# A change to a kernel

A Trainium2 kernel in raw Bass. Each change is traced through the code before it is run; then its result is given, and at the end why.

## The inputs

From the reference program:

~~~python
D_MODEL = 1024
BATCH = 1
SEQ = 512
DEPTH = 2
N_META = 16
CHUNK = 128
Q_BLOCK = 128
CONV_W = 256
CONV_K = 3
RET_HEADS = 4
RET_DK = 64
RET_DV = 64
MLA_HEADS = 8
MLA_NOPE = 64
MLA_ROPE = 32
MLA_V = 64
MLA_QK = MLA_NOPE + MLA_ROPE
Q_LORA = 256
KV_LORA = 128
MIX_OUT = CONV_W + RET_HEADS * RET_DV + MLA_HEADS * MLA_V
D_FF = 4 * D_MODEL
ROPE_BASE = 10000.0
NORM_EPS = 1e-6
IN_SIZES = (CONV_W, CONV_W, CONV_W,
            RET_HEADS * RET_DK, RET_HEADS * RET_DK, RET_HEADS * RET_DV, RET_HEADS * RET_DV,
            Q_LORA, KV_LORA, MLA_ROPE)
D_IN = sum(IN_SIZES)
kernel_name = "hymba_conv_retention_mla_hybrid"
_drawn_inputs = setup_inputs
def setup_inputs(seed: int = 0) -> dict:
    key = jax.random.key(seed)
    ks = jax.random.split(key, 16)
    nrm = jax.random.normal
    def gain(k, shape):
        return 1.0 + 0.02 * nrm(k, shape, jnp.float32)
    return {
        "x": nrm(ks[0], (BATCH, SEQ, D_MODEL), jnp.float32),
        "meta_tokens": nrm(ks[1], (N_META, D_MODEL), jnp.float32),
        "attn_norm_g": gain(ks[2], (DEPTH, D_MODEL)),
        "w_in": nrm(ks[3], (DEPTH, D_MODEL, D_IN), jnp.float32) * D_MODEL ** -0.5,
        "conv_w": nrm(ks[4], (DEPTH, CONV_K, CONV_W), jnp.float32) * CONV_K ** -0.5,
        "ret_gn_g": gain(ks[5], (DEPTH, RET_HEADS, RET_DV)),
        "q_norm_g": gain(ks[6], (DEPTH, Q_LORA)),
        "w_uq": nrm(ks[7], (DEPTH, Q_LORA, MLA_HEADS * MLA_QK), jnp.float32) * Q_LORA ** -0.5,
        "kv_norm_g": gain(ks[8], (DEPTH, KV_LORA)),
        "w_ukv": nrm(ks[9], (DEPTH, KV_LORA, MLA_HEADS * (MLA_NOPE + MLA_V)), jnp.float32) * KV_LORA ** -0.5,
        "q_head_norm_g": gain(ks[10], (DEPTH, MLA_QK)),
        "k_head_norm_g": gain(ks[11], (DEPTH, MLA_QK)),
        "w_out": nrm(ks[12], (DEPTH, MIX_OUT, D_MODEL), jnp.float32) * MIX_OUT ** -0.5,
        "mlp_norm_g": gain(ks[13], (DEPTH, D_MODEL)),
        "w_mlp_in": nrm(ks[14], (DEPTH, D_MODEL, D_FF), jnp.float32) * D_MODEL ** -0.5,
        "w_mlp_out": nrm(ks[15], (DEPTH, D_FF, D_MODEL), jnp.float32) * D_FF ** -0.5,
    }
def setup_inputs(seed=0):
    import zlib
    import numpy as np
    out = dict(_drawn_inputs(seed))
    spreads = {}
    factors = {'ret_gn_g': 7.842,
     'q_norm_g': 8.0,
     'kv_norm_g': 8.0,
     'q_head_norm_g': 8.0,
     'k_head_norm_g': 8.0}
    for name, (base, spread) in spreads.items():
        noise = np.random.default_rng([zlib.crc32(name.encode()), seed]).standard_normal(out[name].shape)
        drawn = base * np.exp(spread * noise) if base else spread * noise
        out[name] = __import__('jax').numpy.asarray(drawn.astype(out[name].dtype))
    for name, factor in factors.items():
        out[name] = (out[name] * factor).astype(out[name].dtype)
    return out
~~~

## The kernel

This version passes the check below. Parts that the changes do not touch are left out, as marked.

~~~python
from contextlib import ExitStack
import concourse.bass as bass
from concourse import mybir
F32 = mybir.dt.float32
F32R = mybir.dt.float32r
BF16 = mybir.dt.bfloat16
ALU = mybir.AluOpType
ACT = mybir.ActivationFunctionType
AX = mybir.AxisListType.X
P = 128
DEPTH, D, SEQ, META = 2, 1024, 512, 16
T = META + SEQ
TH = T // 2
KT = D // P
EPS = 1e-6
CONV_W = 256
RH, RD = 4, 64
NH, NOPE, ROPE, DV = 8, 64, 32, 64
QK = NOPE + ROPE
HG = NH // 2
Q_LORA, KV_LORA = 256, 128
DFF = 4 * D
FG = 1024
NGRP = DFF // FG
NT = 5
OFF_B, OFF_C, OFF_H = 0, 256, 512
OFF_RQ, OFF_RK, OFF_RV, OFF_RG = 768, 1024, 1280, 1536
OFF_CQ, OFF_CKV = 1792, 2048
D_IN = 2208
TA = [(0, META)] + [(META + P * i, P) for i in range(NT - 1)]
TB = [(P * i, min(P, T - P * i)) for i in range(NT)]
N_IN, N_OUT = 18, 8
PRE_TILES = N_IN + N_OUT
GT = 16
L_TILES = PRE_TILES + GT * NGRP
PRE_HALVES = 32
L_HALVES = PRE_HALVES + GT * NGRP
PRE_BLOCKS = PRE_HALVES // 2
L_BLOCKS = L_HALVES // 2
WS = 4
SS = 2
HALVES = ([("T", n) for n in range(6)] + [("U", 0), ("U", 1)] + [("T", 6), ("T", 7)] + [("U", 2), ("U", 3)]
          + [("T", 8), ("T", 9)] + [("U", 4), ("U", 5)] + [("T", n) for n in range(10, PRE_TILES)])
TILE_HALF = {n: i for i, (kind, n) in enumerate(HALVES) if kind == "T"}
MLA_HALF = {n: i for i, (kind, n) in enumerate(HALVES) if kind == "U"}
SLOT = {}
for _n in range(PRE_TILES):
    SLOT[TILE_HALF[_n]] = _n % 4 if _n < 4 or _n >= 18 - 2 else _n % 2
for _n in range(18, PRE_TILES):
    SLOT[TILE_HALF[_n]] = (_n - 18) % 4
SLOT[TILE_HALF[16]], SLOT[TILE_HALF[17]] = 2, 3
for _n in range(6):
    SLOT[MLA_HALF[_n]] = 2 + _n % 2
LOADS = {0: [4], 1: [5], 2: [6], 3: [7], 4: [8], 5: [9], 6: [10, 11, 12], 7: [13], 8: [14, 15, 16], 9: [17],
         10: [18], 11: [19], 12: [20], 13: [21, 22, 23], 14: [24], 15: [25], 16: [26], 17: [27],
         18: [28], 19: [29], 20: [30], 21: [31]}
FREED = {4: ("T", 0), 5: ("T", 1), 6: ("T", 2), 7: ("T", 3), 8: ("T", 4), 9: ("T", 5), 10: ("U", 4), 11: ("U", 4),
         12: ("T", 6), 13: ("T", 7), 14: ("U", 9), 15: ("U", 9), 16: ("T", 8), 17: ("T", 9), 18: ("T", 10),
         19: ("T", 11), 20: ("T", 12), 21: ("T", 13), 22: ("U", 14), 23: ("U", 19), 24: ("T", 14), 25: ("T", 15),
         26: ("T", 16), 27: ("T", 17), 28: ("T", 18), 29: ("T", 19), 30: ("T", 20), 31: ("T", 21)}
GAPS = {5: [], 6: [], 7: [], 8: [], 9: [], 10: [], 11: [], 12: [], 13: []}
_u = 0
_t = 0
for _gap, _cnt in zip(range(5, 14), [3, 2, 3, 2, 3, 2, 3, 2, 0]):
    GAPS[_gap] = [("tr", _t + _i) for _i in range(_u - _t)]
    _t = _u
    GAPS[_gap] += [("u", _u + _i) for _i in range(_cnt)]
    _u += _cnt
AUX_SEQ = [x for g in range(5, 14) for x in GAPS[g]]
AUX_BANK = {x: 4 + i % 4 for i, x in enumerate(AUX_SEQ)}
AUX_PREV = {x: (AUX_SEQ[i - 4] if i >= 4 else None) for i, x in enumerate(AUX_SEQ)}
CONSTS = {}
_c = 0
for _name, _w in (("ident", P), ("perm", P), ("ones", P), ("keep", P), ("rope_c", T), ("rope_s", T),
                  ("tok_c", NT * ROPE), ("tok_s", NT * ROPE), ("g_out", NT * RH), ("g_in", NT * RH),
                  ("eps", 1), ("eps_q", 1)):
    CONSTS[_name] = (_c, _w)
    _c += _w
N_CONST = _c
PARAMS = {}
# ... lines 81 to 85 left out
N_PARAM = _c
NEG = -1e30
def trunk(nc, x, meta, consts, maskneg, params, w_in, w_uq, w_ukv, w_out, w_mlp_in, w_mlp_out, out):
    with ExitStack() as ctx:
        at = [nc.sbuf_base + (-nc.sbuf_base) % 32]
        def own(name, shape, dt=F32):
            size = 4 if dt != BF16 else 2
            for s in shape[1:]:
                size *= s
            off = at[0]
            at[0] += size + (-size) % 32
            return nc.alloc_sbuf_tensor_at(name, shape, dt, offset=off), off
        def over(name, shape, off, dt=F32):
            return nc.alloc_sbuf_tensor_at(name, shape, dt, offset=off)
        def sem(name):
            return ctx.enter_context(nc.semaphore(name))
# ... lines 102 to 105 left out
        yh, yreg = own("yh", [P, KT, T], F32R)
        yl, _ = own("yl", [P, KT, T], F32R)
        stage, _ = own("stage", [P, SS, 2048])
# ... lines 109 to 112 left out
        V, _ = own("V", [P, NT, NH * DV])
# ... lines 114 to 119 left out
        sq0, sqreg = own("sq0", [P, T])
        tmp, tmpreg = own("tmp", [P, T])
        rstd, _ = own("rstd", [P, T])
        gate, _ = own("gate", [P, 2, T])
        raw, _ = own("raw", [P, 2, T])
# ... lines 125 to 138 left out
        cacc = [over("ca0", [P, T], lo + 2 * TB4), over("ca1", [P, T], lo + 3 * TB4)]
# ... lines 140 to 143 left out
        def over_h(name, shape):
            size = 4
            for s in shape[1:]:
                size *= s
            t = over(name, shape, hoff[0])
            hoff[0] += size + (-size) % 32
            assert hoff[0] <= hreg + 2 * KT * TB4
            return t
        SC_OFF = [0, 528, 928, 1200, 1344]
# ... lines 153 to 167 left out
        ps = ctx.enter_context(nc.psum_tensor("ps", [P, 8, 512], F32))
        psf = ps[:, :, :].rearrange("p b c -> p (b c)")
        def C(name, rows=P):
            o, w = CONSTS[name]
            return con[0:rows, o:o + w]
        def PAR(name, i=0, rows=P):
            o, _ = PARAMS[name]
            return par[0:rows, o + i:o + i + 1]
        def pair(b):
            return ps[:, b:b + 2, 0:TH]
        def two(ap):
            return ap.rearrange("p (a b) -> p a b", a=2)
        ident = C("ident")
        lat_sq = [sq0, tmp, acc]
        con_in = sem("con_in")
        settled = sem("settled")
        x_in = sem("x_in")
        par_in = sem("par_in")
        stage_in = [sem(f"stage_in{i}") for i in range(SS)]
        setup = sem("setup")
        w_hi = sem("w_hi")
        w_lo = sem("w_lo")
        t_done = sem("t_done")
        t_read = sem("t_read")
# ... lines 192 to 205 left out
        rq_new, rp_done, rp_read = sem("rq_new"), sem("rp_done"), sem("rp_read")
        rv_tr, rv_read = sem("rv_tr"), sem("rv_read")
        gz_new, gate_new = sem("gz_new"), sem("gate_new")
        yc_new, yc_hi, yc_lo = sem("yc_new"), sem("yc_hi"), sem("yc_lo")
# ... lines 210 to 216 left out
        def settle(eng):
            eng.sem_inc(settled, 1)
        def tile_no(l, n):
            return (l + 1) * L_TILES + n + 1
        def half_no(l, i):
            return l * L_HALVES + i + 1
        W_PRIME = 2
        def grp(l, g, n, per=GT):
            return l * 0 + (l * NGRP + g) * per + n + 1
        block = ctx.enter_context(nc.Block())
        @block.sync
        def _(sp):
# ... lines 229 to 232 left out
            sp.dma_start(xin[:, :, :], x[0].rearrange("(t p) d -> p t d", p=P)).then_inc(x_in, 16)
            def load(l, j, dst, src):
                sp.wait_ge(w_lo, W_PRIME + l * L_HALVES + 2 * (j - 1))
                settle(sp)
                sp.dma_start(dst, src).then_inc(stage_in[j % SS], 16)
            def slab(j, w=256):
                return stage[:, j % SS, 0:KT * w].rearrange("p (k n) -> p k n", k=KT)
            with sp.Fori(0, DEPTH) as l:
                def win(col, w=256):
                    return w_in[l, :, col:col + w].rearrange("(k p) n -> p k n", p=P)
                def uq(c):
                    return w_uq[l, :, c * HG * QK:(c + 1) * HG * QK].rearrange("(k p) n -> p k n", p=P)
                load(l, 0, slab(0), win(OFF_CQ))
                load(l, 1, slab(1, 160), win(OFF_CKV, 160))
                load(l, 2, slab(2), win(OFF_RQ))
                load(l, 3, stage[:, 1, 0:2 * HG * QK].rearrange("p (k n) -> p k n", k=2), uq(0))
                load(l, 4, slab(4), win(OFF_RK))
                load(l, 5, stage[:, 1, 0:2 * HG * QK].rearrange("p (k n) -> p k n", k=2), uq(1))
                load(l, 6, slab(6), win(OFF_RV))
                load(l, 7, stage[:, 1, 0:1024], w_ukv[l])
                for j, col in ((8, OFF_RG), (9, OFF_C), (10, OFF_H), (11, OFF_B)):
                    load(l, j, slab(j), win(col))
                for c in range(4):
                    load(l, 12 + c, slab(12 + c),
                         w_out[l, :, c * 256:(c + 1) * 256].rearrange("(k p) n -> p k n", p=P))
                def group(g):
                    for c in range(4):
                        sp.wait_ge(w_lo, W_PRIME + l * L_HALVES + PRE_HALVES + g * GT + 2 * (c - 1))
                        settle(sp)
                        sp.dma_start(slab(c), w_mlp_in[l, :, bass.ds(g * FG + c * 256, 256)]
                                     .rearrange("(k p) n -> p k n", p=P)).then_inc(stage_in[c % SS], 16)
                    for c in range(4):
                        sp.wait_ge(w_lo, W_PRIME + l * L_HALVES + PRE_HALVES + g * GT + 2 * (c + 3))
                        settle(sp)
                        sp.dma_start(slab(c), w_mlp_out[l, bass.ds(g * FG, FG), c * 256:(c + 1) * 256]
                                     .rearrange("(k p) n -> p k n", p=P)).then_inc(stage_in[c % SS], 16)
                group(0)
# ... lines 270 to 280 left out
        def _(pe):
# ... lines 282 to 293 left out
            def gemm(no, half, slot, rh, rl, ready, cols=P, rows=KT):
                b = 2 * ((no % 2))
                first = True
                for k in range(rows):
                    if ready:
                        ready(k)
                    for w, r in ((wh, rh), (wh, rl), (wl, rh)):
                        for c in range(2):
                            last = mm(ps[:, b + c, 0:TH], w[:, slot, k * P:(k + 1) * P],
                                      r[:, k, c * TH:(c + 1) * TH],
                                      start=(k == 0 and w is wh and r is rh), stop=(k == rows - 1 and w is wl))
                return last
            def tile(l, n, rh, rl, ready=None):
                pe.wait_ge(w_lo, W_PRIME + half_no(l, TILE_HALF[n]))
                pe.wait_ge(t_read, tile_no(l, n - 2))
                gemm(n, TILE_HALF[n], SLOT[TILE_HALF[n]], rh, rl, ready).then_inc(t_done, 1)
            def mean_square(first_bank):
                for c in range(2):
                    last = mm(ps[:, first_bank + c, 0:TH], C("ones"), acc[:, c * TH:(c + 1) * TH],
                              start=True, stop=True)
                last.then_inc(ms_done, 1)
            def group(l, g, kind):
                for m in range(GT):
                    pe.wait_ge(w_lo, W_PRIME + l * L_HALVES + PRE_HALVES + g * GT + m + 1)
                    pe.wait_ge(t_read, (l + 1) * L_TILES + PRE_TILES + g * GT + m - 1)
                    if m < 8:
                        def ready(k):
                            if kind == "first" and m == 0:
                                pe.wait_ge(xm_lo, l * KT + k + 1)
# ... lines 323 to 326 left out
                    else:
                        def ready(k):
                            if m == 8:
                                pe.wait_ge(s_lo, (l * NGRP + g) * 8 + k + 1)
                        gemm(m, None, m % WS, yh, yl, ready).then_inc(t_done, 1)
            with pe.Fori(0, DEPTH) as l:
                def aux_free(item):
                    prev = AUX_PREV[item]
                    if prev is not None:
                        kind, i = prev
                        pe.wait_ge(u_read if kind == "u" else tr_read, l * 20 + i + 1)
                def unit(u):
                    b = AUX_BANK[("u", u)]
                    aux_free(("u", u))
                    c, tt = u // NT % 2, u % NT
                    t0 = TA[tt][0]
                    if u < 10:
                        if u == 0:
                            pe.wait_ge(lat_lo, l * 3 + 2)
                        if tt == 0:
                            pe.wait_ge(w_lo, W_PRIME + half_no(l, MLA_HALF[2 * c + 1]))
                        for k in range(2):
                            s = SLOT[MLA_HALF[2 * c + k]]
                            for a, w in ((ch, wh), (cl, wh), (ch, wl)):
                                last = mm(ps[:, b, 0:HG * QK], a[:, k, t0:t0 + P], w[:, s, 0:HG * QK],
                                          start=(k == 0 and a is ch and w is wh), stop=(k == 1 and w is wl))
                    else:
                        if u == 10:
                            pe.wait_ge(lat_lo, l * 3 + 3)
                        if tt == 0:
                            pe.wait_ge(w_lo, W_PRIME + half_no(l, MLA_HALF[4 + c]))
                        s = SLOT[MLA_HALF[4 + c]]
                        for a, w in ((ch, wh), (cl, wh), (ch, wl)):
                            last = mm(ps[:, b, :], a[:, 2, t0:t0 + P], w[:, s, 0:512],
                                      start=(a is ch and w is wh), stop=(w is wl))
                    last.then_inc(u_done, 1)
                def unit_transpose(u):
                    b = AUX_BANK[("tr", u)]
                    aux_free(("tr", u))
                    R = TA[u % NT][1]
                    pe.wait_ge(u_tok, l * 20 + u + 1)
                    settle(pe)
                    for h in range(HG):
                        last = nc.tensor.transpose(ps[0:QK, b, h * P:h * P + R],
                                                   qn[0:R, u % 3, h * QK:(h + 1) * QK], ident[0:R, 0:R])
                    last.then_inc(tr_done, 1)
                def gap(n):
                    for kind, i in GAPS.get(n, []):
                        (unit if kind == "u" else unit_transpose)(i)
                def swap_halves(i):
                    b = 4 + 2 * (i % 2)
                    pe.wait_ge(rq_new, l * 4 + i + 1)
                    if i >= 2:
                        pe.wait_ge(rp_read, l * 4 + i - 1)
                    for c in range(2):
                        last = mm(ps[:, b + c, 0:TH], C("perm"), rqk[:, i, c * TH:(c + 1) * TH],
                                  start=True, stop=True)
                    last.then_inc(rp_done, 1)
                for n in range(N_IN):
                    def ready(k):
                        if n == 0:
                            pe.wait_ge(xa_lo, l * KT + k + 1)
# ... lines 389 to 406 left out
                        pe.wait_ge(raw_new, l * 4 + 4)
                        settle(pe)
                        for tt, (t0, R) in enumerate(TA):
                            last = nc.tensor.transpose(ps[0:R, 6, tt * ROPE:(tt + 1) * ROPE],
                                                       krT[96:P, t0:t0 + R], ident[96:P, 96:P])
                        last.then_inc(kr_tr, 1)
                        pe.wait_ge(lat_std, l * 2 + 2)
                        pe.wait_ge(kr_read, l + 1)
                    gap(n)
                    if n == 13:
                        pe.wait_ge(tr_read, l * 20 + 20)
                        swap_halves(0)
                        swap_halves(1)
                    if n == 14:
                        swap_halves(2)
                        swap_halves(3)
                    if n == 15:
                        pe.wait_ge(gz_new, l * 4 + 2)
                        pe.wait_ge(rp_read, l * 4 + 4)
                        for it, (t0, R) in enumerate(TB):
                            for f in range(2):
                                o = (it % 2) * 256 + f * P
                                last = nc.tensor.transpose(ps[0:R, 4 + it // 2, o:o + P],
                                                           raw[:, f, t0:t0 + R], ident)
                        last.then_inc(rv_tr, 1)
                def ret_scores(h):
# ... lines 433 to 453 left out
                def ret_sum(h):
                    pe.wait_ge(rs_mask, l * 4 + h + 1)
                    if h == 0:
                        pe.wait_ge(t_read, tile_no(l, N_IN - 1))
                    for it, (i0, R) in enumerate(TB):
                        for jt in range(it + 1):
                            j0, K = TB[jt]
                            o = SC_OFF[jt] + i0 - j0
                            last = mm(ps[0:R, it // 2, (it % 2) * 256 + h * RD:(it % 2) * 256 + (h + 1) * RD],
                                      sc[0:K, h % 2, o:o + R], vtok[0:K, jt, h * RD:(h + 1) * RD],
                                      start=(jt == 0), stop=(jt == it))
                    last.then_inc(ro_done, 1)
# ... lines 466 to 473 left out
                def s_bank(item):
                    return 4 + 2 * (item % 2)
                def item_no(u):
                    return u if u < NH else u + 2
                def scores(u):
                    tt, h = u // NH, u % NH
                    q0, R = TA[tt]
                    L = q0 + R
# ... lines 482 to 501 left out
                def p_transpose(u):
                    tt, h = u // NH, u % NH
                    R = TA[tt][1]
# ... lines 505 to 518 left out
                def p_v(u):
                    tt, h = u // NH, u % NH
                    R = TA[tt][1]
# ... lines 522 to 534 left out
                def y_transpose(tt):
                    R = TA[tt][1]
                    pe.wait_ge(a_o, l * NT + tt + 1)
                    settle(pe)
                    for f in range(4):
                        last = nc.tensor.transpose(ps[:, 2, f * P:f * P + R], yo[0:R, f * P:(f + 1) * P],
                                                   ident[0:R, 0:R])
                    last.then_inc(a_ytr, 1)
# ... lines 543 to 568 left out
                for n in range(N_IN, PRE_TILES):
                    def ready(k):
                        if n == N_IN:
                            if k < 2:
                                pe.wait_ge(yc_lo, l * 2 + k + 1)
                            elif k < 4:
                                pe.wait_ge(yr_lo, l * 2 + k - 1)
                            elif k == 4:
                                pe.wait_ge(ya_lo, l * NT + NT)
# ... lines 578 to 593 left out
        def pt_read(eng, copy, l, u):
            tt = u // NH
            eng.wait_ge(a_tr, l * 40 + u + 1)
            if u - 3 >= NH:
                eng.wait_ge(a_pv, l * 40 + u - 2)
            src, dst = ps[:, u % 2, 0:tt * P], pt[:, u % 3, 0:tt * P]
            if u > NH:
                eng.wait_ge(a_pt, l * 32 + u - 8)
            if copy is None:
                nc.vector.tensor_copy(dst, src).then_inc(a_pt, 1)
            else:
                copy(dst, src, ACT.Copy).then_inc(a_pt, 1)
        def y_hi(act, A, l, tt):
            t0, R = TA[tt]
            act.wait_ge(a_ytr, l * NT + tt + 1)
            A(yh[:, 4:8, t0:t0 + R], ps[:, 2, :].rearrange("p (f t) -> p f t", f=4)[:, :, 0:R],
              ACT.Copy).then_inc(ya_hi, 1)
        @block.scalar
        def _(act):
            A = nc.scalar.activation
            act.wait_ge(con_in, 32)
            act.wait_ge(par_in, 16)
            def x_split(g, k, sem_new, sem_hi, value):
                act.wait_ge(sem_new, value)
                A(hh[:, k, :], xT[:, k, :], ACT.Copy, scale=PAR(g, k)).then_inc(sem_hi, 1)
            for k in range(KT):
                x_split("attn_g", k, xa_new, xa_hi, k + 1)
            def source(i):
                st = stage[:, (i // 2) % SS, :]
                h = i % 2
                if HALVES[i] == ("T", 2):
                    return st[:, 0:KT * 160].rearrange("p (k n) -> p k n", k=KT)[:, :, 0:P], KT
                if HALVES[i] == ("T", 3):
                    return st[:, 0:KT * 160].rearrange("p (k n) -> p k n", k=KT)[:, :, 32:160], KT
                if HALVES[i][0] == "T":
                    return st.rearrange("p (k n) -> p k n", k=KT)[:, :, h * P:(h + 1) * P], KT
                w = HG * QK if HALVES[i][1] < 4 else 512
                return st[:, h * w:(h + 1) * w], w
            def hi(l, i):
# ... lines 633 to 638 left out
                else:
# ... lines 640 to 642 left out
                    else:
                        act.wait_ge(u_done, l * 20 + n + 1)
                A(dst, src, ACT.Copy).then_inc(w_hi, 1)
            def mlp_hi(l, g, m, freed):
                j = m // 2
                act.wait_ge(stage_in[j % SS], 16 * (l * (L_BLOCKS // 2) + PRE_BLOCKS // 2 + g * 4 + j // 2 + 1))
                act.wait_ge(t_done, freed)
                A(wh[:, m % WS, :].rearrange("p (k n) -> p k n", k=KT),
                  stage[:, j % SS, :].rearrange("p (k n) -> p k n", k=KT)[:, :, (m % 2) * P:(m % 2 + 1) * P],
                  ACT.Copy).then_inc(w_hi, 1)
            def root(value):
                act.wait_ge(ms_done, value)
                A(two(tmp[:, :]), pair(4), ACT.Sqrt, bias=C("eps"), scale=1.0 / D).then_inc(std_new, 1)
            def group(l, g, kind):
                for m in range(GT):
# ... lines 658 to 662 left out
                    if m < 8:
                        act.wait_ge(s_new, (l * NGRP + g) * 8 + m + 1)
                        A(yh[:, m, :], ts[:, m % 2, :], ACT.Copy).then_inc(s_hi, 1)
                    elif kind == "last":
                        if m == 8:
                            act.wait_ge(par_in, 16 * (l + 2))
                        x_split("attn_g", m - 8, xa_new, xa_hi, (l + 1) * KT + m - 7)
            with act.Fori(0, DEPTH) as l:
                def unit(u):
                    b = AUX_BANK[("u", u)]
                    c, tt = u // NT % 2, u % NT
                    R = TA[tt][1]
                    s = [sq0, sq1][u % 2]
                    if u == 0:
                        act.wait_ge(kr_ss, l + 1)
                    act.wait_ge(u_done, l * 20 + u + 1)
                    if u >= 10:
                        A(V[0:R, tt, c * HG * DV:(c + 1) * HG * DV].rearrange("p (h d) -> p h d", h=HG),
                          ps[0:R, b, :].rearrange("p (h d) -> p h d", h=HG)[:, :, NOPE:], ACT.Copy)
                    if u >= 2:
                        act.wait_ge(u_ss, l * 20 + u - 1)
                    if u < 10:
                        A(s[0:R, 0:HG * QK], ps[0:R, b, 0:HG * QK], ACT.Square).then_inc(u_sq, 1)
                    else:
                        A(s[0:R, 0:HG * NOPE].rearrange("p (h d) -> p h d", h=HG),
                          ps[0:R, b, :].rearrange("p (h d) -> p h d", h=HG)[:, :, 0:NOPE],
                          ACT.Square).then_inc(u_sq, 1)
                def unit_root(u):
                    tt = u % NT
                    R = TA[tt][1]
                    act.wait_ge(u_ss, l * 20 + u + 1)
                    if u < 10:
                        A(ust[0:R, u, :], uss[0:R, u % 3, :], ACT.Sqrt, bias=C("eps_q", R),
                          scale=1.0).then_inc(u_std, 1)
                    else:
                        A(ust[0:R, u, :], uss[0:R, u % 3, :], ACT.Sqrt, bias=small[0:R, 8 + tt:9 + tt],
                          scale=1.0 / QK).then_inc(u_std, 1)
                def unit_read(u):
                    b = AUX_BANK[("tr", u)]
                    c, tt = u // NT % 2, u % NT
                    t0, R = TA[tt]
                    act.wait_ge(tr_done, l * 20 + u + 1)
                    dst, g = (qT, "qh_g") if u < 10 else (kT, "kh_g")
                    A(dst[0:QK, c * HG:(c + 1) * HG, t0:t0 + R],
                      ps[0:QK, b, :].rearrange("p (h t) -> p h t", h=HG)[:, :, 0:R], ACT.Copy,
                      scale=PAR(g, 0, QK)).then_inc(tr_read, 1)
                for i in range(4):
                    hi(l, i)
                for n in range(N_IN):
# ... lines 712 to 719 left out
                    if n == 4:
# ... lines 721 to 723 left out
                        for k in range(3):
                            act.wait_ge(lat_new, l * 3 + k + 1)
                            A(ch[:, k, :], [raw[:, 0, :], raw[:, 1, :], ckv[:, :]][k], ACT.Copy).then_inc(lat_hi, 1)
                    items = GAPS.get(n, [])
                    for kind, i in items:
                        if kind == "tr":
                            unit_read(i)
                    us = [i for kind, i in items if kind == "u"]
                    for i in us[:2]:
                        unit(i)
                    for j, i in enumerate(us):
                        unit_root(i)
                        if j == 0 and len(us) == 3:
                            unit(us[2])
                    if n in (16, 17):
                        act.wait_ge(yc_new, l * 2 + n - 15)
                        A(yh[:, n - 16, :], [raw[:, 0, :], raw[:, 1, :]][n - 16], ACT.Copy).then_inc(yc_hi, 1)
                    if n == 14:
                        for f in range(2):
                            act.wait_ge(gz_new, l * 4 + 3 + f)
                            A(gate[:, f, :], gate[:, f, :], ACT.Silu).then_inc(gate_new, 1)
                    for i in LOADS[n]:
                        hi(l, i)
                for h in range(RH):
                    if h >= 2:
                        act.wait_ge(ro_done, l * 4 + h - 1)
                    act.wait_ge(rs_done, l * 12 + 3 * h + 1)
                    A(two(sc[:, h % 2, 0:T]), pair(4), ACT.Copy).then_inc(rs_read, 1)
                    act.wait_ge(rs_done, l * 12 + 3 * h + 2)
                    A(sc[:, h % 2, T:T + 400], ps[:, 6, 0:400], ACT.Copy).then_inc(rs_read, 1)
                    act.wait_ge(rs_done, l * 12 + 3 * h + 3)
                    A(sc[:, h % 2, 928:928 + 416], ps[:, 7, 0:416], ACT.Copy).then_inc(rs_read, 1)
                    A(sc[0:META, h % 2, 1344:1360], ps[0:META, 7, 416:432], ACT.Copy).then_inc(rs_read, 1)
                act.wait_ge(ro_ss, l + 1)
                A(small[:, 32:52], small[:, 52:72], ACT.Sqrt, bias=C("eps"), scale=1.0 / RD).then_inc(ro_std, 1)
                for u in range(40):
                    tt, h = u // NH, u % NH
                    q0, R = TA[tt]
                    L = q0 + R
# ... lines 763 to 771 left out
                    if u == 9:
                        for f in range(2):
                            act.wait_ge(yr_new, l * 2 + f + 1)
                            A(yh[:, 2 + f, :], gate[:, f, :], ACT.Copy).then_inc(yr_hi, 1)
                    if h == 3 and tt:
                        y_hi(act, A, l, tt - 1)
# ... lines 778 to 790 left out
            for i in range(1, 8, 2):
                act.wait_ge(fin_tr, i + 1)
                t, f = i // 2, i % 2
                act.wait_ge(fin_read, i)
                A(xout[:, t, f * 512:(f + 1) * 512], ps[:, i % 4, :], ACT.Copy).then_inc(fin_read, 1)
        @block.vector
        def _(dve):
            TT = nc.vector.tensor_tensor
            TS = nc.vector.tensor_scalar
            STT = nc.vector.scalar_tensor_tensor
# ... lines 801 to 809 left out
            def x_low(g, k, sem_hi, sem_lo, value):
                dve.wait_ge(sem_hi, value)
                STT(hl[:, k, :], xT[:, k, :], PAR(g, k), hh[:, k, :].bitcast(F32), ALU.mult,
                    ALU.subtract).then_inc(sem_lo, 1)
            for k in range(KT):
                b = 2 * (k % 2)
# ... lines 816 to 823 left out
            def source(i):
                st = stage[:, (i // 2) % SS, :]
                h = i % 2
                if HALVES[i] == ("T", 2):
                    return st[:, 0:KT * 160].rearrange("p (k n) -> p k n", k=KT)[:, :, 0:P], KT
                if HALVES[i] == ("T", 3):
                    return st[:, 0:KT * 160].rearrange("p (k n) -> p k n", k=KT)[:, :, 32:160], KT
                if HALVES[i][0] == "T":
                    return st.rearrange("p (k n) -> p k n", k=KT)[:, :, h * P:(h + 1) * P], KT
                w = HG * QK if HALVES[i][1] < 4 else 512
                return st[:, h * w:(h + 1) * w], w
            def low(l, i):
                dve.wait_ge(w_hi, half_no(l, i))
                src, n = source(i)
                s = SLOT[i]
                if n == KT:
                    h, o = (w[:, s, :].rearrange("p (k n) -> p k n", k=KT) for w in (wh, wl))
                else:
                    h, o = (w[:, s, 0:n] for w in (wh, wl))
                TT(o, src, h.bitcast(F32), ALU.subtract).then_inc(w_lo, 1)
            def mlp_low(l, g, m):
                dve.wait_ge(w_hi, l * L_HALVES + PRE_HALVES + g * GT + m + 1)
                h, o = (w[:, m % WS, :].rearrange("p (k n) -> p k n", k=KT) for w in (wh, wl))
                src = stage[:, (m // 2) % SS, :].rearrange("p (k n) -> p k n", k=KT)
                TT(o, src[:, :, (m % 2) * P:(m % 2 + 1) * P], h.bitcast(F32), ALU.subtract).then_inc(w_lo, 1)
            def invert(value):
                dve.wait_ge(std_new, value)
                nc.vector.reciprocal(rstd[:, :], tmp[:, :])
                drain()
            def x_add(k, no, value, done):
                dve.wait_ge(t_done, value)
                TT(two(xT[:, k, :]), pair(2 * (no % 2)), two(xT[:, k, :]), ALU.add).then_inc(t_read, 1)
                drain()
                if done is not None:
                    dve.sem_inc(done, 1)
            def group(l, g, kind):
                for m in range(GT):
# ... lines 861 to 873 left out
                    if m < 8:
                        dve.wait_ge(s_hi, (l * NGRP + g) * 8 + m + 1)
                        TT(yl[:, m, :], ts[:, m % 2, :], yh[:, m, :].bitcast(F32), ALU.subtract).then_inc(s_lo, 1)
                    elif kind == "last":
                        if m == 8:
                            dve.wait_ge(par_in, 16 * (l + 2))
                        x_low("attn_g", m - 8, xa_hi, xa_lo, (l + 1) * KT + m - 7)
            with dve.Fori(0, DEPTH) as l:
                def unit_sum(u):
                    R = TA[u % NT][1]
                    w = QK if u < 10 else NOPE
                    dve.wait_ge(u_sq, l * 20 + u + 1)
                    if u >= 3:
                        dve.wait_ge(u_std, l * 20 + u - 2)
                    nc.vector.tensor_reduce(
                        uss[0:R, u % 3, :], [sq0, sq1][u % 2][0:R, 0:HG * w].rearrange("p (h d) -> p h d", h=HG),
                        AX, ALU.add).then_inc(u_ss, 1)
                def unit_norm(u):
                    b = AUX_BANK[("u", u)]
                    tt = u % NT
                    R = TA[tt][1]
                    dve.wait_ge(u_std, l * 20 + u + 1)
                    nc.vector.reciprocal(ust[0:R, u, :], ust[0:R, u, :])
                    drain()
                    if u >= 3:
                        dve.wait_ge(tr_done, l * 20 + u - 2)
                    o = qn[0:R, u % 3, :].rearrange("p (h d) -> p h d", h=HG)
                    r = ust[0:R, u, :].unsqueeze(2)
                    if u < 10:
                        TT(o, ps[0:R, b, 0:HG * QK].rearrange("p (h d) -> p h d", h=HG),
                           r.broadcast_to([R, HG, QK]), ALU.mult).then_inc(u_read, 1)
                        drain()
                        HR = ROPE // 2
                        tc, tsn = (rt[0:R, i, :].rearrange("p (h d) -> p h d", h=HG) for i in range(2))
                        def tab(i, a, c):
                            return tabs[0:R, i, tt, a:c].unsqueeze(1).broadcast_to([R, HG, c - a])
                        TT(tc, o[:, :, NOPE:QK], tab(0, 0, ROPE), ALU.mult)
                        TT(tsn[:, :, 0:HR], o[:, :, NOPE + HR:QK], tab(1, 0, HR), ALU.mult)
                        TT(tsn[:, :, HR:ROPE], o[:, :, NOPE:NOPE + HR], tab(1, HR, ROPE), ALU.mult)
                        drain()
                        TT(o[:, :, NOPE:QK], tc, tsn, ALU.add).then_inc(u_tok, 1)
                    else:
                        TT(o[:, :, 0:NOPE], ps[0:R, b, :].rearrange("p (h d) -> p h d", h=HG)[:, :, 0:NOPE],
                           r.broadcast_to([R, HG, NOPE]), ALU.mult).then_inc(u_read, 1)
                        TT(o[:, :, NOPE:QK], krg[0:R, tt, :].unsqueeze(1).broadcast_to([R, HG, ROPE]),
                           r.broadcast_to([R, HG, ROPE]), ALU.mult)
                        drain()
                        dve.sem_inc(u_tok, 1)
                def scaled(n, dst, rows=slice(0, P)):
                    dve.wait_ge(t_done, tile_no(l, n))
                    b = 2 * (n % 2)
                    return TT(two(dst), ps[rows, b:b + 2, 0:TH], two(rstd[rows, :]), ALU.mult)
                def freed():
                    drain()
                    dve.sem_inc(t_read, 1)
                def rope_tables():
                    for i, (g, t) in enumerate((("qrope_g", "tok_c"), ("qrope_g", "tok_s"), ("krope_g", "tok_c"),
# ... lines 931 to 936 left out
                        else:
                            HR = ROPE // 2
# ... lines 939 to 946 left out
                for n in range(N_IN):
                    if n < 2:
                        scaled(n, raw[:, n, :])
                    elif n == 2:
                        scaled(n, ckv[:, :])
                    elif n == 3:
                        scaled(n, krT[96:P, :], slice(96, P))
                    elif n < 8:
                        scaled(n, rqk[:, n - 4, :])
                    elif n < 10:
                        scaled(n, raw[:, n - 8, :])
                    elif n < 12:
                        scaled(n, gate[:, n - 10, :])
                    elif n < 14:
                        scaled(n, cu[n - 12][:, :])
                    elif n < 16:
                        scaled(n, sq0[:, :])
                    else:
                        scaled(n, raw[:, n - 16, :])
                    freed()
                    if n < 4:
                        dve.sem_inc(raw_new, 1)
                    if 4 <= n < 8:
                        dve.sem_inc(rq_new, 1)
                    if 8 <= n < 12:
                        dve.sem_inc(gz_new, 1)
                    if n in (14, 15):
                        f = n - 14
                        TT(cu[f][:, :], cu[f][:, :], sq0[:, :], ALU.mult)
                        drain()
                        TS(cacc[f][:, :], cu[f][:, :], PAR("conv", 3 * f + 2), None, ALU.mult)
                        drain()
                        STT(cacc[f][:, 1:T], cu[f][:, 0:T - 1], PAR("conv", 3 * f + 1), cacc[f][:, 1:T],
                            ALU.mult, ALU.add)
                        drain()
                        STT(cacc[f][:, 2:T], cu[f][:, 0:T - 2], PAR("conv", 3 * f), cacc[f][:, 2:T],
                            ALU.mult, ALU.add)
                    if n == 4:
# ... lines 985 to 992 left out
                        for k in range(3):
                            dve.wait_ge(lat_hi, l * 3 + k + 1)
                            TT(cl[:, k, :], [raw[:, 0, :], raw[:, 1, :], ckv[:, :]][k], ch[:, k, :].bitcast(F32),
                               ALU.subtract).then_inc(lat_lo, 1)
                    if n == 5:
                        nc.vector.memset(kr[:, 0, :], 0.0)
# ... lines 999 to 1004 left out
                        HR = ROPE // 2
                        t1 = sq0[:, 0:NT * ROPE].rearrange("p (t d) -> p t d", t=NT)
                        t2 = tmp[:, 0:NT * ROPE].rearrange("p (t d) -> p t d", t=NT)
                        TT(t2, kr[:, :, :], kr[:, :, :], ALU.mult)
                        TT(krg[:, :, :], kr[:, :, :], tabs[:, 2, :, :], ALU.mult)
# ... lines 1010 to 1014 left out
                        drain()
                        TS(small[:, 8:8 + NT], small[:, 8:8 + NT], 1.0 / QK, EPS, ALU.mult, ALU.add)
                        drain()
                        dve.sem_inc(kr_ss, 1)
                    us = [i for kind, i in GAPS.get(n, []) if kind == "u"]
                    for i in us:
                        unit_sum(i)
                    for i in us:
                        unit_norm(i)
                    for i in {13: (0, 1), 14: (2, 3)}.get(n, ()):
                        dve.wait_ge(rp_done, l * 4 + i + 1)
                        TT(two(sq0[:, :]), pair(4 + 2 * (i % 2)), two(C("rope_s")), ALU.mult)
                        TT(rqk[:, i, :], rqk[:, i, :], C("rope_c"), ALU.mult)
                        drain()
                        TT(rqk[:, i, :], rqk[:, i, :], sq0[:, :], ALU.add)
                        drain()
                        dve.sem_inc(rp_read, 1)
                    if n == 15:
                        dve.wait_ge(rv_tr, l + 1)
                        for it, (t0, R) in enumerate(TB):
                            o = (it % 2) * 256
                            gi = CONSTS["g_in"][0] + it * RH
                            TT(vtok[0:R, it, :].rearrange("p (h d) -> p h d", h=RH),
                               ps[0:R, 4 + it // 2, o:o + 256].rearrange("p (h d) -> p h d", h=RH),
                               con[0:R, gi:gi + RH].unsqueeze(2).broadcast_to([R, RH, RD]), ALU.mult)
                        drain()
                        dve.sem_inc(rv_read, 1)
                    if n >= 16:
                        f = n - 16
                        TT(raw[:, f, :], raw[:, f, :], cacc[f][:, :], ALU.mult).then_inc(yc_new, 1)
                    for i in LOADS[n]:
                        low(l, i)
                    if n >= 16:
                        dve.wait_ge(yc_hi, l * 2 + f + 1)
                        TT(yl[:, f, :], raw[:, f, :], yh[:, f, :].bitcast(F32), ALU.subtract).then_inc(yc_lo, 1)
                for h in range(RH):
                    dve.wait_ge(rs_read, l * 16 + 4 * h + 4)
                    for j, (t0, R) in enumerate(TB):
                        o = SC_OFF[j]
                        last = TT(sc[0:R, h % 2, o:o + R], sc[0:R, h % 2, o:o + R], C("keep", R)[:, 0:R], ALU.mult)
                    drain()
                    dve.sem_inc(rs_mask, 1)
                dve.wait_ge(ro_done, l * 4 + 4)
                for it, (t0, R) in enumerate(TB):
# ... lines 1059 to 1071 left out
                def biggest(u):
                    tt = u // NH
                    q0, R = TA[tt]
                    it = u if u < NH else u + 2
                    b = 4 + 2 * (it % 2)
                    dve.wait_ge(a_s, l * 40 + u + 1)
                    nc.vector.tensor_reduce(nmax[0:R, u:u + 1], psf[0:R, b * 512:b * 512 + q0 + R], AX, ALU.max,
                                            negate=True).then_inc(a_max, 1)
                def ptm_read(u):
                    R = TA[u // NH][1]
                    dve.wait_ge(a_tr, l * 40 + u + 1)
                    if u >= 2:
                        dve.wait_ge(a_pv, l * 40 + u - 1)
                    copy(ptm[0:META, u % 2, 0:R], ps[0:META, 2, 0:R]).then_inc(a_ptm, 1)
                def normalised(tt):
                    R = TA[tt][1]
                    dve.wait_ge(a_pv, l * 40 + tt * NH + NH)
                    nc.vector.reciprocal(esum[0:R, tt * NH:(tt + 1) * NH], esum[0:R, tt * NH:(tt + 1) * NH])
                    drain()
                    if tt:
                        dve.wait_ge(a_ytr, l * NT + tt)
                    TT(yo[0:R, :].rearrange("p (h d) -> p h d", h=NH),
                       ps[0:R, 3, :].rearrange("p (h d) -> p h d", h=NH),
                       esum[0:R, tt * NH:(tt + 1) * NH].unsqueeze(2).broadcast_to([R, NH, DV]),
                       ALU.mult).then_inc(a_o, 1)
                def y_low(tt):
                    t0, R = TA[tt]
                    dve.wait_ge(ya_hi, l * NT + tt + 1)
                    TT(yl[:, 4:8, t0:t0 + R], ps[:, 2, :].rearrange("p (f t) -> p f t", f=4)[:, :, 0:R],
                       yh[:, 4:8, t0:t0 + R].bitcast(F32), ALU.subtract).then_inc(ya_lo, 1)
                for u in range(41):
                    if u < 40:
# ... lines 1104 to 1126 left out
                    if u == 12:
                        for f in range(2):
                            dve.wait_ge(yr_hi, l * 2 + f + 1)
                            TT(yl[:, 2 + f, :], gate[:, f, :], yh[:, 2 + f, :].bitcast(F32),
                               ALU.subtract).then_inc(yr_lo, 1)
                    if u % NH == 1 and u > NH:
                        normalised(u // NH - 1)
# ... lines 1134 to 1179 left out
    def put(name, a):
        o, w = CONSTS[name]
        c[:, o:o + w] = a
# ... lines 1183 to 1187 left out
    def angles(dim):
        inv = f(1.0) / (f(10000.0) ** (np.arange(0, dim, 2, dtype=f) / f(dim)))
        ang = np.arange(T, dtype=f)[:, None] * inv[None, :]
        return np.cos(ang).astype(f), np.sin(ang).astype(f)
# ... lines 1192 to 1210 left out
def kernel(x, meta_tokens, attn_norm_g, w_in, conv_w, ret_gn_g, q_norm_g, w_uq, kv_norm_g, w_ukv,
# ... lines 1212 to 1217 left out
    def put(name, a):
        o, w = PARAMS[name]
        par[:DEPTH, :a.shape[1], o:o + w] = a
# ... lines 1221 to 1235 left out
    args = [nc.dram_tensor(n, a.shape, mybir.dt.from_np(a.dtype), kind="ExternalInput").ap()
            for n, a in arrays.items()]
    out = nc.dram_tensor("out_dram", (1, SEQ, D), F32, kind="ExternalOutput").ap()
# ... lines 1239 to 1241 left out
~~~

## The check

Each version is built for the chip and then run in the instruction-level simulator with its race detector on. The run must end, and the outputs must be finite and agree with the reference within bounds. A version can fail by a data race, a semaphore race, a deadlock, NaN or inf, wrong values, a read of memory that it has not written, or a refusal by the build. The simulator fills memory that was never written with NaN and refuses most reads of bytes that still belong to an earlier tile.

## Change 1, to the kernel above

~~~diff
--- before.py
+++ after.py
@@ -39,8 +39,8 @@
 L_BLOCKS = L_HALVES // 2
 WS = 4
 SS = 2
-HALVES = ([("T", n) for n in range(6)] + [("U", 0), ("U", 1)] + [("T", 6), ("T", 7)] + [("U", 2), ("U", 3)]
-          + [("T", 8), ("T", 9)] + [("U", 4), ("U", 5)] + [("T", n) for n in range(10, PRE_TILES)])
+HALVES = ([("T", n) for n in range(6)] + [("U", 0), ("U", 1)] + [("T", n) for n in range(6, 10)] + [("U", 2), ("U", 3)]
+          + [("T", 10), ("T", 11)] + [("U", 4), ("U", 5)] + [("T", n) for n in range(12, PRE_TILES)])
 TILE_HALF = {n: i for i, (kind, n) in enumerate(HALVES) if kind == "T"}
 MLA_HALF = {n: i for i, (kind, n) in enumerate(HALVES) if kind == "U"}
 SLOT = {}
@@ -51,22 +51,22 @@
 SLOT[TILE_HALF[16]], SLOT[TILE_HALF[17]] = 2, 3
 for _n in range(6):
     SLOT[MLA_HALF[_n]] = 2 + _n % 2
-LOADS = {0: [4], 1: [5], 2: [6], 3: [7], 4: [8], 5: [9], 6: [10, 11, 12], 7: [13], 8: [14, 15, 16], 9: [17],
+LOADS = {0: [4], 1: [5], 2: [6], 3: [7], 4: [8], 5: [9], 6: [10], 7: [11, 12, 13], 8: [14], 9: [15, 16, 17],
          10: [18], 11: [19], 12: [20], 13: [21, 22, 23], 14: [24], 15: [25], 16: [26], 17: [27],
          18: [28], 19: [29], 20: [30], 21: [31]}
-FREED = {4: ("T", 0), 5: ("T", 1), 6: ("T", 2), 7: ("T", 3), 8: ("T", 4), 9: ("T", 5), 10: ("U", 4), 11: ("U", 4),
-         12: ("T", 6), 13: ("T", 7), 14: ("U", 9), 15: ("U", 9), 16: ("T", 8), 17: ("T", 9), 18: ("T", 10),
+FREED = {4: ("T", 0), 5: ("T", 1), 6: ("T", 2), 7: ("T", 3), 8: ("T", 4), 9: ("T", 5), 10: ("T", 6), 11: ("T", 7),
+         12: ("U", 4), 13: ("U", 4), 14: ("T", 8), 15: ("T", 9), 16: ("U", 9), 17: ("U", 9), 18: ("T", 10),
          19: ("T", 11), 20: ("T", 12), 21: ("T", 13), 22: ("U", 14), 23: ("U", 19), 24: ("T", 14), 25: ("T", 15),
          26: ("T", 16), 27: ("T", 17), 28: ("T", 18), 29: ("T", 19), 30: ("T", 20), 31: ("T", 21)}
-GAPS = {5: [], 6: [], 7: [], 8: [], 9: [], 10: [], 11: [], 12: [], 13: []}
+GAPS = {n: [] for n in range(6, 15)}
 _u = 0
 _t = 0
-for _gap, _cnt in zip(range(5, 14), [3, 2, 3, 2, 3, 2, 3, 2, 0]):
+for _gap, _cnt in zip(range(6, 15), [3, 2, 3, 2, 3, 2, 3, 2, 0]):
     GAPS[_gap] = [("tr", _t + _i) for _i in range(_u - _t)]
     _t = _u
     GAPS[_gap] += [("u", _u + _i) for _i in range(_cnt)]
     _u += _cnt
-AUX_SEQ = [x for g in range(5, 14) for x in GAPS[g]]
+AUX_SEQ = [x for g in range(6, 15) for x in GAPS[g]]
 AUX_BANK = {x: 4 + i % 4 for i, x in enumerate(AUX_SEQ)}
 AUX_PREV = {x: (AUX_SEQ[i - 4] if i >= 4 else None) for i, x in enumerate(AUX_SEQ)}
 CONSTS = {}
@@ -247,10 +247,11 @@
                 load(l, 2, slab(2), win(OFF_RQ))
                 load(l, 3, stage[:, 1, 0:2 * HG * QK].rearrange("p (k n) -> p k n", k=2), uq(0))
                 load(l, 4, slab(4), win(OFF_RK))
-                load(l, 5, stage[:, 1, 0:2 * HG * QK].rearrange("p (k n) -> p k n", k=2), uq(1))
-                load(l, 6, slab(6), win(OFF_RV))
-                load(l, 7, stage[:, 1, 0:1024], w_ukv[l])
-                for j, col in ((8, OFF_RG), (9, OFF_C), (10, OFF_H), (11, OFF_B)):
+                load(l, 5, slab(5), win(OFF_RV))
+                load(l, 6, stage[:, 0, 0:2 * HG * QK].rearrange("p (k n) -> p k n", k=2), uq(1))
+                load(l, 7, slab(7), win(OFF_RG))
+                load(l, 8, stage[:, 0, 0:1024], w_ukv[l])
+                for j, col in ((9, OFF_C), (10, OFF_H), (11, OFF_B)):
                     load(l, j, slab(j), win(col))
                 for c in range(4):
                     load(l, 12 + c, slab(12 + c),
@@ -413,14 +414,14 @@
                         pe.wait_ge(lat_std, l * 2 + 2)
                         pe.wait_ge(kr_read, l + 1)
                     gap(n)
-                    if n == 13:
+                    if n == 14:
                         pe.wait_ge(tr_read, l * 20 + 20)
                         swap_halves(0)
                         swap_halves(1)
-                    if n == 14:
+                    if n == 15:
                         swap_halves(2)
                         swap_halves(3)
-                    if n == 15:
+                    if n == 16:
                         pe.wait_ge(gz_new, l * 4 + 2)
                         pe.wait_ge(rp_read, l * 4 + 4)
                         for it, (t0, R) in enumerate(TB):
@@ -738,7 +739,7 @@
                     if n in (16, 17):
                         act.wait_ge(yc_new, l * 2 + n - 15)
                         A(yh[:, n - 16, :], [raw[:, 0, :], raw[:, 1, :]][n - 16], ACT.Copy).then_inc(yc_hi, 1)
-                    if n == 14:
+                    if n == 15:
                         for f in range(2):
                             act.wait_ge(gz_new, l * 4 + 3 + f)
                             A(gate[:, f, :], gate[:, f, :], ACT.Silu).then_inc(gate_new, 1)
@@ -1021,7 +1022,7 @@
                         unit_sum(i)
                     for i in us:
                         unit_norm(i)
-                    for i in {13: (0, 1), 14: (2, 3)}.get(n, ()):
+                    for i in {14: (0, 1), 15: (2, 3)}.get(n, ()):
                         dve.wait_ge(rp_done, l * 4 + i + 1)
                         TT(two(sq0[:, :]), pair(4 + 2 * (i % 2)), two(C("rope_s")), ALU.mult)
                         TT(rqk[:, i, :], rqk[:, i, :], C("rope_c"), ALU.mult)
@@ -1029,7 +1030,7 @@
                         TT(rqk[:, i, :], rqk[:, i, :], sq0[:, :], ALU.add)
                         drain()
                         dve.sem_inc(rp_read, 1)
-                    if n == 15:
+                    if n == 16:
                         dve.wait_ge(rv_tr, l + 1)
                         for it, (t0, R) in enumerate(TB):
                             o = (it % 2) * 256
~~~

### Trace

1. The hunks, in order.
- `HALVES`: T6..T9 become halves 8..11, U2,U3 halves 12,13, T10,T11 halves 14,15, and U4,U5 halves 16,17; T12 starts at 18 as before. `SLOT` entries move with them.
- `LOADS`: steps 6..9 now convert [10], [11,12,13], [14], [15,16,17].
- `FREED`: entries 10..17 are permuted.
- `GAPS`, `AUX_SEQ`: units and transposes move from gaps 5..13 to 6..14, on banks 4..7.
- sync `load`: blocks 5..8 become RV, uq(1), RG, w_ukv in `stage`.
- PE: the swaps move from 13/14 to 14/15, and the RV transposes (reading `raw`, writing banks 4..6, `rv_tr`) from 15 to 16.
- ScalarE: the Silu of `gate` moves from 14 to 15.
- VectorE: the rotation (`sq0`, `rqk`, `rp_read`) moves from 13/14 to 14/15, and the write of `vtok` from 15 to 16.

2. Do the staged blocks match the halves? Block j holds halves 2j and 2j+1. Block 5 is halves 10,11 = T8,T9, which are RV by `scaled(n, raw[:, n - 8, :])`; block 6 is 12,13 = U2,U3, uq(1) in slot 0; block 7 is T10,T11 = RG; block 8 is U4,U5, w_ukv, 1024 wide in slot 0. `source` uses `stage[:, (i // 2) % SS, :]`, so i=12 gives 0 and i=16 gives 0. The sources agree.

3. Are the weight slots freed by the right reader? T6 (half 8) takes slot 0 after T4. T8 (half 10) takes slot 0, freed by T6. T9 takes slot 1, freed by T7. U2,U3 take slots 2,3 after unit 4, the last reader of U0,U1. T10,T11 follow T8,T9 in slots 0,1. U4,U5 follow unit 9. T12 in half 18 still follows T10. Halves 22,23 still follow units 14 and 19. Every entry names the previous occupant's last use.

4. Could the load order deadlock? Gaps now hold units 6: 0-2, 7: 3-4, 8: 5-7, 9: 8-9, 10: 10-12, 11: 13-14, 12: 15-17, 13: 18-19, and gap 14 only transposes 18,19. Step 7 converts 12,13 after unit 4, which runs in gap 7. Unit 5 in gap 8 needs those halves. Step 9 converts 16,17 after unit 9 in gap 9, and unit 10 in gap 10 needs half 16. Tile 8 needs half 10 from step 6, tile 9 half 11 from step 7, tile 10 half 14 from step 8 and tile 11 half 15 from step 9. Half 23 at step 13 needs unit 19, which is in gap 13. No cycle appears in these printed waits.

5. Does the later rotation collide on `sq0` or banks 4..7? At n=14 VectorE writes `sq0` by `scaled`, consumes it in `TT(cu[f]...)`, drains, and only afterwards writes the rotation product. Units 18,19 squared into `sq0`,`sq1` at n=13 and their sums precede this in VectorE's own program, each sum feeding `u_ss` and a root awaited by `unit_norm`. On PE, `pe.wait_ge(tr_read, l * 20 + 20)` stands before `swap_halves(0)`, so the auxiliary banks are read out first. Swaps 2 and 3 wait on `rp_read` values l*4+1 and l*4+2. That place closes.

6. Silu at 15 waits `gz_new` l*4+3 and l*4+4, posted at VectorE steps 10 and 11. It neither deadlocks nor reads early; the later users come through the retention stage.

7. Units 18,19 now run at gap 13, beside the writing of `cu[1]`. Whether `cu` overlays anything those units use lies in the omitted allocation lines; this stays undecided and nothing rests on it.

8. Now the RV transposes. Who else writes `raw`? VectorE writes RV at n=8,9 into `raw[:, 0, :]` and `raw[:, 1, :]`. The next writers are `scaled(n, raw[:, n - 16, :])` at n=16 and n=17. Formerly the transposes stood at n=15, and VectorE waited `rv_tr` inside its own n=15 block, so both overwrites came after. Now the wait is in VectorE's n=16 block, which follows `scaled(16, raw[:, 0, :])` and `freed()`.

9. Does PE's order repair this? Where is tile 16 issued relative to the transposes? The tile call is in omitted lines, but the position is bounded: `ready` is defined at the top of the loop body, and the lines from `gap(n)` to `last.then_inc(rv_tr, 1)` are printed, followed directly by `def ret_scores(h)`. No tile call stands after `gap(n)`, so it is before. PE therefore issues tile 16, with `t_done` on its last matmul, then waits `gz_new` l*4+2 and `rp_read` l*4+4, then transposes.

10. Numbers for l=0: `tile_no(0, 16)` is L_TILES + 17. VectorE's `scaled` waits `t_done` for that value and overwrites all T=528 columns of `raw[:, 0, :]`. PE's waits are `gz_new` >= 2 (posted at step 9) and `rp_read` >= 4 (posted at the end of VectorE step 15). Both are met without regard to VectorE step 16. So once tile 16 completes, VectorE may write `raw[:, 0, :]` while PE runs ten transposes, of which five read `raw[:, 0, t0:t0 + R]`.

11. Does any edge order the pair? VectorE's wait on `rv_tr` comes after the write; PE awaits nothing posted after the write before transposing. `t_done` covers tile 16, which PE issued before the transposes, so it says nothing about their reads. The Trainium skill's architecture overview says engines run in parallel and synchronize only through semaphores, and that unsynced concurrent access to the same memory is a hazard. The pair is unordered in both layers. `raw[:, 1, :]` is safe: its write at step 17 follows VectorE's `rv_tr` wait.

12. What values would result? A transpose that lost the race would turn B-projection data into `vtok`, so wrong values could follow. The unordered access itself is present on every schedule.

13. Remaining place: banks 4..6 at step 16. PE waits `rp_read` l*4+4, posted after the last rotation's drain, so the swap results have been read. VectorE reads the transposes after `rv_tr`. This is ordered.

14. Weighing: slot, stage and load orders hold as traced; the undecided `cu` overlay is secondary. The certain fault is the write of `raw[:, 0, :]` by `scaled` at n=16 against PE's RV transposes, with no semaphore between them. The forecast is a data race on `raw`, ahead of any wrong values that it would cause.

Verdict before the run: it fails with a data race (chance of passing: 3 in 100).

### Result

The version failed with a data race.

~~~text
RaceCondition: Single-core race (core 0)
WRITE(raw_70) without proper synchronization with prior op READ(raw_70) which is PE instruction #1048, but this WRITE is only synchronized with PE instructions through #1047.
Prior Instruction I-1875 :  PE Matmult wait:S[rp_read]>=R[PE_tmp_943] out=[dt.float32@ps_set+2048:[[4096, 128], [1, 128]]] in=[dt.float32@con_60_set:[[1930, 128], [1, 128]], dt.float32@raw_70_set:[[1056, 128], [1, 128]]] start_tensor_calc=True stop_tensor_calc=True is_transpose=True tile_size=(128, 128) tile_position=(0, 0) 
Current Instruction I-8106 : DVE TensorTensor wait:S[t_done]>=R[DVE_tmp_8103] out=[dt.float32@raw_70_set:[[1056, 128], [1, 528]]] in=[dt.float32@ps_set:[[4096, 128], [512, 2], [1, 264]], dt.float32@rstd_68_set:[[528, 128], [1, 528]]] op=AluOpType.mult 
~~~

## Trying a fix

Steps 8 to 11 found it: the READ is PE's RV transpose of `raw`, #1048, waiting on `rp_read`; the WRITE is `scaled(16, raw[:, 0, :])`, whose `t_done` covers PE through #1047. Transposes must precede tile 16, so both `n == 16` blocks return to 15.

~~~diff
--- before.py
+++ after.py
@@ -422,5 +422,5 @@
                         swap_halves(2)
                         swap_halves(3)
-                    if n == 16:
+                    if n == 15:
                         pe.wait_ge(gz_new, l * 4 + 2)
                         pe.wait_ge(rp_read, l * 4 + 4)
@@ -1031,5 +1031,5 @@
                         drain()
                         dve.sem_inc(rp_read, 1)
-                    if n == 16:
+                    if n == 15:
                         dve.wait_ge(rv_tr, l + 1)
                         for it, (t0, R) in enumerate(TB):
~~~

VectorE now waits `rv_tr` at step 15, before either overwrite of `raw`. PE issues swaps 2 and 3 first, and VectorE's rotations post `rp_read` l*4+4 before its `rv_tr` wait, so no cycle forms and banks 4 to 6 are read out. The first layer ran up to tile 16, which speaks against an earlier overlay fault. Left-out lines of the retention stage, and the second layer, remain the risk. Chance of passing: 88 in 100.

The patched version passed the check.

The pass confirms that the pair on `raw` is ordered again in both layers; the patched version was not run on a chip. The patch cures the fault. "Transposes must precede tile 16" is too strong: VectorE's `rv_tr` wait could also stand ahead of `scaled` at n=16. Given up is the later place of the RV block: PE again waits for rotations 2 and 3 before tile 16, as in the first kernel. Neither hunk was run alone.

## Why change 1 failed

The rule comes from code and message: a write must be ordered after another engine's read of the bytes it overwrites, by a semaphore increment that comes on completion of that read or is ordered after it. In the first kernel VectorE waited `rv_tr` at n=15, before step 16 overwrote `raw`, and PE issued the transposes before tile 16. The Trainium skill's architecture overview says that engines run in parallel and unsynced access is a real hazard, so a chip could put wrong values in `vtok` (not run).

The trace in hindsight. The forecast was right. Steps 8 to 11 decided it. Step 9 placed the tile call from left-out lines; the message's #1047 and #1048 agree with that. Step 6's remark on later users of `gate` and step 7's `cu` overlay also rested on left-out lines. The patched version keeps the Silu at 15 and units 18 and 19 in gap 13 and passes the simulator, which settles both there, not on a chip.

To carry over. When a read and the consumer's wait on it are moved one pipeline step later, check whether any write ahead of the wait's new place reuses the same buffer, and whether the semaphore that guards that write covers the moved read or only instructions ahead of it.
